# A change to a kernel

A Trainium2 kernel in raw Bass. Each change is traced through the code before it is run; then its result is given, and at the end why.

## The inputs

From the reference program:

~~~python
D_MODEL = 1024
BATCH = 1
SEQ = 256
DEPTH = 1
DEC_BATCH = 8
DEC_SEQ = 8
PAST_LEN = 2048
PAGE_SIZE = 128
N_META = 16
RET_HEADS = 4
RET_DK = D_MODEL // RET_HEADS
RET_DV = 2 * RET_DK
RET_CHUNK = 128
CONV_CH = D_MODEL
CONV_WIDTH = 31
N_EXPERTS = 16
N_GROUPS = 4
EXPERTS_PER_GROUP = N_EXPERTS // N_GROUPS
TOP_K = 2
D_EXPERT = D_MODEL
ROPE_BASE = 10000.0
LN_EPS = 1e-5
N_Q = RET_HEADS * RET_DK
N_K = RET_HEADS * RET_DK
N_V = RET_HEADS * RET_DV
N_G = RET_HEADS * RET_DV
N_GLU = 2 * CONV_CH
N_MERGE = 2 * D_MODEL
N_IN = N_Q + N_K + N_V + N_G + N_GLU + N_MERGE
SPLITS = (N_Q, N_Q + N_K, N_Q + N_K + N_V, N_Q + N_K + N_V + N_G,
          N_Q + N_K + N_V + N_G + CONV_CH, N_Q + N_K + N_V + N_G + N_GLU,
          N_Q + N_K + N_V + N_G + N_GLU + D_MODEL)
kernel_name = "retention_conformer_conv_grouped_moe_deepnorm_step"
_drawn_inputs = setup_inputs
def setup_inputs(seed: int = 0) -> dict:
    key = jax.random.key(seed)
    ks = jax.random.split(key, 24)
    f32 = jnp.float32
    beta = (8.0 * DEPTH) ** -0.25
    nrm = lambda k_, shp: jax.random.normal(k_, shp, dtype=f32)
    col_scale = jnp.ones((N_IN,), f32).at[N_Q + N_K:N_Q + N_K + N_V].set(beta)
    return {
        "x_prompt": nrm(ks[0], (BATCH, SEQ, D_MODEL)),
        "x_sample": nrm(ks[1], (DEC_BATCH, DEC_SEQ, D_MODEL)),
        "state_ret": 0.1 * nrm(ks[2], (DEPTH, DEC_BATCH, RET_HEADS, RET_DK, RET_DV)),
        "state_conv": 0.5 * nrm(ks[3], (DEPTH, DEC_BATCH, CONV_WIDTH - 1, CONV_CH)),
        "meta_tokens": nrm(ks[4], (N_META, D_MODEL)),
        "w_in": nrm(ks[5], (DEPTH, D_MODEL, N_IN)) * (D_MODEL ** -0.5) * col_scale,
        "b_in": 0.02 * nrm(ks[6], (DEPTH, N_IN)),
        "w_ret_o": nrm(ks[7], (DEPTH, N_V, D_MODEL)) * (N_V ** -0.5) * beta,
        "conv_w": nrm(ks[8], (DEPTH, CONV_WIDTH, CONV_CH)) * (CONV_WIDTH ** -0.5),
        "conv_b": 0.02 * nrm(ks[9], (DEPTH, CONV_CH)),
        "conv_ln_g": 1.0 + 0.02 * nrm(ks[10], (DEPTH, CONV_CH)),
        "conv_ln_b": 0.02 * nrm(ks[11], (DEPTH, CONV_CH)),
        "w_conv_o": nrm(ks[12], (DEPTH, CONV_CH, D_MODEL)) * (CONV_CH ** -0.5) * beta,
        "b_conv_o": 0.02 * nrm(ks[13], (DEPTH, D_MODEL)),
        "w_out": nrm(ks[14], (DEPTH, D_MODEL, D_MODEL)) * (D_MODEL ** -0.5) * beta,
        "ln1_g": 1.0 + 0.02 * nrm(ks[15], (DEPTH, D_MODEL)),
        "ln1_b": 0.02 * nrm(ks[16], (DEPTH, D_MODEL)),
        "ln2_g": 1.0 + 0.02 * nrm(ks[17], (DEPTH, D_MODEL)),
        "ln2_b": 0.02 * nrm(ks[18], (DEPTH, D_MODEL)),
        "w_router": nrm(ks[19], (D_MODEL, N_EXPERTS)) * (D_MODEL ** -0.5),
        "b_router": 0.01 * nrm(ks[20], (N_EXPERTS,)),
        "w_gate": nrm(ks[21], (DEPTH, N_EXPERTS, D_MODEL, D_EXPERT)) * (D_MODEL ** -0.5),
        "w_up": nrm(ks[22], (DEPTH, N_EXPERTS, D_MODEL, D_EXPERT)) * (D_MODEL ** -0.5),
        "w_down": nrm(ks[23], (DEPTH, N_EXPERTS, D_EXPERT, D_MODEL)) * (D_EXPERT ** -0.5) * beta,
    }
def setup_inputs(seed=0):
    import zlib
    import numpy as np
    out = dict(_drawn_inputs(seed))
    spreads = {}
    factors = {'conv_ln_g': 4.014,
     'conv_ln_b': 8.0,
     'b_conv_o': 3.886,
     'ln2_g': 8.191,
     'ln2_b': 8.308,
     'b_router': 2.851}
    for name, (base, spread) in spreads.items():
        noise = np.random.default_rng([zlib.crc32(name.encode()), seed]).standard_normal(out[name].shape)
        drawn = base * np.exp(spread * noise) if base else spread * noise
        out[name] = __import__('jax').numpy.asarray(drawn.astype(out[name].dtype))
    for name, factor in factors.items():
        out[name] = (out[name] * factor).astype(out[name].dtype)
    return out
~~~

## The kernel

This version passes the check below. Parts that the changes do not touch are left out, as marked.

~~~python
import numpy as np
import concourse.bass as bass
from concourse import mybir
from contextlib import ExitStack
D = 1024
KT = D // 128
H = 4
DK, DV = 256, 512
NB, NI = 8, 8
NS = NB * NI
NM, SEQ = 16, 256
NP = NM + SEQ
T = NS + NP
TT = 112
NT = T // TT
CW = 31
# ... lines 17 to 27 left out
HQ, HKP, HKS, HGAM, HS = 0, NS, NS + NT, NS + NT + NB, NS + NT + NB + 1
TB = {}
# ... lines 30 to 33 left out
    TB[_n] = (_at, _at + _w)
    _at += _w
TBW = _at
VUB, VUA, VG, VCB, VCW = 0, 2, 4, 8, 10
NV = VCW + 2 * CW
VQK = NV
NVQ = NV + 4
# ... lines 41 to 50 left out
def constants():
# ... lines 52 to 63 left out
    tab = np.zeros((128, TBW), f)
# ... lines 65 to 72 left out
    heads = np.zeros((128, H, HS))
    for h in range(H):
        lg = log_g[h]
        full = np.where(ok, np.exp(np.maximum(diff, 0) * lg) * scale, 0.0)
# ... lines 77 to 81 left out
        for r in range(2):
            mine = (seq[:TT] < NB) & (seq[:TT] // 4 == r)
# ... lines 84 to 87 left out
class Stage:
    def __init__(self, before, names, times=1):
        self.base = before.base + before.n * before.times if before else 0
        self.uses0 = before.uses_after() if before else [1] * 8
        self.n, self.times = len(names), times
        turn = list(before.turn) if before else [0, 0]
        self.at, self.bank, self.local = {}, {}, {}
# ... lines 95 to 106 left out
        self.turn = turn
# ... lines 108 to 113 left out
    def used(self, name, it=0):
        b = self.bank[name]
        return it * self.per[b] + (self.uses0[b] + self.local[name])
# ... lines 117 to 122 left out
def alone(eng, waits_met):
    eng.sem_inc(waits_met, 1)
class Units:
    def __init__(self, before, n, times, last, tail):
        self.base = before.base + before.n * before.times if before else 0
        self.n, self.times, self.last, self.tail = n, times, last, tail
    def idx(self, u, it=0):
        return it * self.n + (self.base + u)
def program(nc, x_prompt, x_sample, state_ret, state_conv, meta_tokens, w_in, b_in, w_ret_o, conv_w, conv_b,
# ... lines 132 to 137 left out
    ds = bass.ds
    W2 = TT * 2
    ctx = ExitStack()
    with ctx:
        base = [(nc.sbuf_base + 31) // 32 * 32]
        high = [0]
        def sb(name, shape, dt=f32):
            size = 4 * int(np.prod(shape[1:]))
            t = nc.alloc_sbuf_tensor_at(name, shape, dt, offset=base[0])
            base[0] += (size + 31) // 32 * 32
            high[0] = max(high[0], base[0])
            return t
        def sem(name):
            return ctx.enter_context(nc.semaphore(name))
        tab = sb("tab", [128, TBW])
        vec = sb("vec", [128, H, NVQ])
# ... lines 154 to 160 left out
        raw = sb("raw", [128, 2, 2048])
        hi = sb("hi", [128, 2, 2048], f32r)
        lo = sb("lo", [128, 2, 2048], f32r)
        cT = sb("cT", [128, KT, T])
        retT = sb("retT", [128, KT, T])
# ... lines 166 to 177 stand in the diff
        rt = sb("rt", [128, 4, T])
        v_tok = sb("v_tok", [TT, NT, DV])
        vb = sb("vb", [TT, DV])
        kdp = sb("kdp", [TT, NT, 256])
        kds_hi = sb("kds_hi", [TT, 2, 256], f32r)
        v_hi = sb("v_hi", [TT, DV], f32r)
# ... lines 184 to 190 stand in the diff
        base[0] -= 2 * 4 * 4 * T
        kds_lo = sb("kds_lo", [TT, 2, 256], f32r)
        v_lo = sb("v_lo", [TT, DV], f32r)
        assert base[0] <= after
        base[0] = after
        ps_out = sb("ps_out", [128, 2, DV])
        u_tok = sb("u_tok", [NS, 256])
        up_tok = sb("up_tok", [CW - 1, 256])
        stats = sb("stats", [TT, NT, 6])
        mv = sb("mv", [TT, NT, 2])
        rs = sb("rs", [TT, 2, NT])
        base[0] = phase
        x_in = sb("x_in", [TT, NT, D])
        vrows = sb("vrows", [NV, H, 128])
# ... lines 205 to 207 left out
        base[0] = phase
# ... lines 209 to 223 left out
        base[0] = persistent
# ... lines 225 to 243 left out
        base[0] = phase
# ... lines 245 to 248 left out
        base[0] = phase + 4 * NT * D
        yo = sb("yo", [CAP, 2, D])
        base[0] = phase + 2 * 4 * NT * D
# ... lines 252 to 255 left out
        base[0] = phase + 2 * 4 * NT * D
        y_back = sb("y_back", [TT, 2 * NT, D])
        base[0] = phase
        h_hi = sb("h_hi", [128, KT, T], f32r)
        h_lo = sb("h_lo", [128, KT, T], f32r)
        base[0] = phase + 2 * 4 * NT * D + DR * 8192
        x1T_hi = sb("x1T_hi", [128, KT, T], f32r)
        x1T_lo = sb("x1T_lo", [128, KT, T], f32r)
        assert base[0] <= phase + 2 * 4 * NT * D + MR * 8192 + 2 * 4 * D
        base[0] = shared - 4 * 2 * KT * CAP
        sgm = sb("sgm", [128, 2, 2, T])
        h_f = sb("h_f", [128, 2, T])
        assert base[0] <= phase
# ... lines 269 to 280 stand in the diff
        VAR = Stage(GATE1, ["Pvar"])
        GATE2 = Stage(VAR, ["Fmc0", "Fmc1", "Fmr0", "Fmr1"], 2)
        CONV = Stage(GATE2, ["Fc0", "Fc1", "Fc2", "Fc3"], 2)
        WOUT = Stage(CONV, [x for n in range(2) for x in [f"-wp{n}{t}" for t in range(NT)] + [f"Pw{n}{t}" for t in range(NT)]])
# ... lines 285 to 288 left out
        def expert_groups(p, following):
            return ([f"-g{p}0a", f"Fg{p}0", f"-u{p}0a", f"Fu{p}0", f"-g{p}1a", f"Fg{p}1", f"Pht{p}0"]
                    + [f"Pxt{p}{j}" for j in range(2)] * following + [f"-u{p}1a", f"Fu{p}1", f"-d{p}0a", f"Pht{p}1", f"-d{p}1a",
                       f"Pd{p}0", f"Pd{p}1"])
# ... lines 293 to 299 stand in the diff
        NORMS = 2 * H
        U_MOE = Units(None, 12, NE, [f"{x}{2 * j + 1}" for j in range(4) for x in "gu"] + ["dp02", "d02", "dp12", "d12"], [3, 3])
        def unit_groups(p):
            return [f"g{p}0a", f"g{p}0", f"u{p}0a", f"u{p}0", f"g{p}1a", f"g{p}1", f"u{p}1a", f"u{p}1",
                    f"d{p}0a", f"d{p}1a", f"d{p}0", f"d{p}1"]
        U_PAIR = Units(None, 24, NE // 2, unit_groups(0) + unit_groups(1), None)
        LEAD, MLEAD = 2, MR
        group_done = sem("group_done")
        evac = [sem(f"evac{i}") for i in range(8)]
        raw_full = [sem(f"raw_full{i}") for i in range(2)]
        hi_ready, lo_ready = sem("hi_ready"), sem("lo_ready")
        mraw_full = [sem(f"mraw_full{i}") for i in range(MR)]
        mhi_ready, mlo_ready = sem("mhi_ready"), sem("mlo_ready")
        s_tab, s_x, s_rows, s_xhi = sem("s_tab"), sem("s_x"), sem("s_rows"), sem("s_xhi")
# ... lines 314 to 320 stand in the diff
        kds_ready, v_ready, vhi_ready, vlo_ready = (sem(n) for n in ("kds_ready", "v_ready", "vhi_ready", "vlo_ready"))
        conv_done = sem("conv_done")
        rv_ready, rstd_done = sem("rv_ready"), sem("rstd_done")
        dve_step = sem("dve_step")
# ... lines 325 to 343 left out
        waits_met = sem("waits_met")
# ... lines 345 to 352 left out
        def T_view(t, slot):
            return t[:, slot, :].rearrange("p (k n) -> p k n", k=4)
        def seqs(ap):
            return ap[:, 0:128].rearrange("p (c r i) -> p c r i", c=4, i=NI)[:, :, 0:2, :]
        def windows(c):
            return W[:, c, :].rearrange("p (n w) -> p n w", n=NW)
# ... lines 359 to 368 left out
        def _(sp):
            sp.sem_inc(lo_ready, LEAD)
            sp.sem_inc(mlo_ready, MLEAD)
            for i in range(8):
                sp.sem_inc(evac[i], 1)
            sp.dma_start(tab[:], tables).then_inc(s_tab, 16)
            for b in range(NB):
                sp.dma_start(x_in[place(b):place(b) + NI, 0, :], x_sample[b]).then_inc(s_x, 16)
# ... lines 377 to 382 left out
            def unit(units, u, it, parts, view=F_view):
                c = units.idx(u, it)
                at_least(sp, lo_ready, c - 1 + LEAD)
                alone(sp, waits_met)
                slot = u % 2
                for a, b, src in parts:
                    sp.dma_start(view(raw, slot)[:, :, a:b], src).then_inc(raw_full[slot], 16)
# ... lines 390 to 407 left out
            def pair_unit(v, it):
# ... lines 409 to 415 left out
                src = w[0][ds(e, 1)].rearrange("e (t p) n -> p (e t) n", p=128)
# ... lines 417 to 431 left out
            with sp.Else():
                for i in range(MR):
                    sp.wait_ge(mraw_full[i], 16)
                with sp.Fori(0, NE) as e:
                    for u in range(12):
# ... lines 437 to 440 left out
                        if u < 8:
                            src = (w_gate, w_up)[u % 2][0][ds(e, 1)].rearrange("e (t p) n -> p (e t) n", p=128)
                            sp.dma_start(F_view(mraw, slot_), src[:, :, 256 * (u // 2):256 * (u // 2) + 256]).then_inc(mraw_full[slot_], 16)
                        else:
                            n, half = divmod(u - 8, 2)
                            src = w_down[0][ds(e, 1)].rearrange("e (t p) n -> p (e t) n", p=128)
# ... lines 447 to 467 left out
        def _(pool):
            def rows(dst, src):
# ... lines 470 to 604 left out
        def _(pe):
            def group(stage, name, it, mms, begin=True, m=128, n=512):
                for out, a, b, s, e in mms:
                    i = pe.matmul(out, a, b, start=s, stop=e)
                i.then_inc(group_done, 1)
            def room(stage, name, it):
                at_least(pe, evac[stage.bank[name]], stage.used(name, it))
            def split_ready(units, u, it):
                pe.wait_ge(lo_ready, units.idx(u, it) + (1 + LEAD))
            def three(out, w_h, w_l, x_h, x_l, first, last):
                return [(out, w_h, x_h, first, False), (out, w_h, x_l, False, False), (out, w_l, x_h, False, last)]
            def f_group(stage, name, it, wh, wl, cols, xh, xl, kts=KT):
                room(stage, name, it)
                out = bank[stage.bank[name]][:, 0:T]
                mms = []
                for k in range(kts):
                    mms += three(out, wh[:, k, cols], wl[:, k, cols], xh[:, k, :], xl[:, k, :], k == 0, k == kts - 1)
                group(stage, name, it, mms)
# ... lines 623 to 636 left out
            def turn(stage, name, it, parts):
                room(stage, name, it)
                alone(pe, waits_met)
                for out, in_, n in parts:
                    i = pe.transpose(out, in_, ident[0:n, 0:n])
                i.then_inc(group_done, 1)
# ... lines 643 to 714 left out
            pe.wait_ge(s_tab, 16)
# ... lines 716 to 728 left out
            for n in [f"xt{i}" for i in range(6)]:
                pe.wait_ge(evac[PRE.bank[n]], PRE.used(n) + 1)
            for h in range(H):
                for u, name in enumerate(("ub", "ua", "q", "k")):
# ... lines 733 to 739 left out
                    for m in range(2):
                        cols = slice(m * 128, (m + 1) * 128) if u < 2 else slice(m, 256, 2)
                        f_group(HEAD, f"{name}{m}", h, wh, wl, cols, xT_hi, xT_lo)
                pe.wait_ge(stream_ready, h * 2 + 2)
# ... lines 744 to 762 left out
                for j in range(2):
                    u = 6 + j
                    split_ready(U_HEAD, u, h)
                    for m in range(2):
                        f_group(HEAD, f"g{2 * j + m}", h, F_view(hi, u % 2), F_view(lo, u % 2), slice(m * 128, (m + 1) * 128), xT_hi, xT_lo)
                    if j == 0:
                        scores(2)
# ... lines 770 to 776 stand in the diff
                    mms = [(out, att[:, ATT_AT[i] + (t - i) * TT:ATT_AT[i] + (t - i + 1) * TT], v_tok[:, i, :], i == 0, i == t)
                           for i in range(t + 1)]
                    if t == 0:
                        for a, l, r, s, e in mms:
                            pe.matmul(a, l, r, start=s, stop=e)
# ... lines 782 to 784 left out
                        for r in range(2):
                            for p in range(2):
                                for c in range(4):
                                    i = pe.matmul(bank[HEAD.bank[name]][32 * c:32 * c + QC, :], qdiag[:, p, c + 4 * r, :], st[:, c + 4 * r, p, :],
                                                  start=False, stop=(r == 1 and p == 1), skip_group_check=True)
# ... lines 790 to 823 stand in the diff
                    for m in range(2):
                        f_group(stage, f"{name}{m}", j, F_view(hi, u), F_view(lo, u), slice(m * 128, (m + 1) * 128), xT_hi, xT_lo)
            gates(GATE, 0, 0)
            pe.wait_ge(conv_done, 1)
            ones = tab[:, TB["mean"][0]:TB["mean"][1]]
            pe.wait_ge(evac[HEAD.bank["wr7"]], HEAD.used("wr7", H - 1) + 1)
            room(MEAN, "mean", 0)
# ... lines 831 to 848 left out
            def router(t):
                for n in (2 * t, 2 * t + 1):
                    pe.wait_ge(evac[X1T.bank[f"xt{n}"]], X1T.used(f"xt{n}") + 1)
# ... lines 852 to 870 left out
            last.then_inc(group_done, 1)
# ... lines 872 to 876 left out
        def split_hi(act, units, stage, u, it, R, RH, src, dst, full, ready, used=0):
            slot, hslot = u % R, u % RH
            act.wait_ge(full[slot], (it * (units.n // R) + ((units.base + u) // R + 1 + used)) * 16)
            if u >= RH:
                act.wait_ge(group_done, stage.done(units.last[u - RH], it))
            else:
                act.wait_ge(group_done, stage.start(it) - sum(units.tail[:RH - 1 - u]))
            act.activation(dst[:, hslot, :], src[:, slot, :], ACT.Copy).then_inc(ready, 1)
        def split_lo(dve, units, u, it, R, RH, src, h, l, hready, lready):
            dve.wait_ge(hready, units.idx(u, it) + 1)
            dve.tensor_tensor(l[:, u % RH, :], src[:, u % R, :], h[:, u % RH, :].bitcast(f32), ALU.subtract).then_inc(lready, 1)
        def took(stage, name, it=0):
            return evac[stage.bank[name]], stage.used(name, it) + 1
        @block.scalar
        def _(act):
# ... lines 892 to 895 left out
            def full(stage, name, it=0):
                act.wait_ge(group_done, stage.done(name, it))
                return bank[stage.bank[name]], evac[stage.bank[name]]
            for i in range(6):
                b, e = full(PRE, f"xt{i}")
                t, j = divmod(i, 2)
                act.activation(xT_hi[:, 4 * j:4 * j + 4, t * TT:(t + 1) * TT], b[:, 0:4 * TT].rearrange("p (k n) -> p k n", k=4), ACT.Copy).then_inc(s_xhi, 1)
            b, e = full(PRE, "vec")
            act.activation(vec[:, :, 0:NV], b[:, 0:H * NV].rearrange("p (h n) -> p h n", h=H), ACT.Copy).then_inc(e, 1)
            b, e = full(PRE, "bqk")
            for p in range(2):
                i = act.activation(vec[:, :, VQK:VQK + 4].rearrange("p h (q r) -> p r q h", r=2)[:, p],
                                   b[:, 8 * p:8 * p + 8].rearrange("p (q h) -> p q h", q=2), ACT.Copy)
            i.then_inc(e, 1)
            b, e = full(PRE, "vec2")
# ... lines 911 to 924 stand in the diff
                for c in range(2):
                    act.wait_ge(*took(HEAD, f"ua{c}", h))
                    act.activation(us[:, c, :].rearrange("p (r c i) -> p c r i", r=2, c=4), seq_windows(c)[:, :, :, CW - 1:WW], ACT.Copy)
                    act.activation(E[:, c, CW - 1:CW - 1 + 48].rearrange("p (c r i) -> p c r i", c=3, r=2), early_windows(c)[:, :, :, CW - 1:WW], ACT.Copy)
                    act.activation(E[:, c, CW - 1 + 48:EXT].rearrange("p (n i) -> p n i", i=NI), windows(c)[:, 14:NW, CW - 1:WW], ACT.Copy).then_inc(stream_ready, 1)
                    act.wait_ge(stream_ready, h * 2 + (c + 1))
                    act.activation(early_windows(c)[:, :, :, 0:CW - 1], prompt_windows(c, 0, 6).rearrange("p (c r) w -> p c r w", c=3), ACT.Copy)
                    act.activation(windows(c)[:, 14:NW, 0:CW - 1], prompt_windows(c, 6, 34), ACT.Copy).then_inc(windows_ready, 1)
# ... lines 933 to 936 left out
                act.activation(u_tok[:, :], b[0:NS, 0:256], ACT.Copy).then_inc(e, 1)
                b, e = full(HEAD, "uP", h)
                act.activation(up_tok[:, :], b[0:CW - 1, 0:256], ACT.Copy).then_inc(e, 1)
# ... lines 940 to 948 left out
                act.activation(kdp[:, 2, :], b[0:TT, 0:256], ACT.Copy, scale=hs[0:TT, HKP + 2:HKP + 3]).then_inc(e, 1)
                act.wait_ge(v_ready, h + 1)
                act.activation(v_hi[:, :], v_tok[:, 0, :], ACT.Copy).then_inc(vhi_ready, 1)
                act.wait_ge(rope_ready, h * 4 + 4)
                for j in range(2):
                    for m in range(2 * j, 2 * j + 2):
# ... lines 955 to 969 stand in the diff
                act.wait_ge(rv_ready, NORMS + 1)
                act.activation(rstd_c[:, :], rstd_c[:, :], ACT.Sqrt).then_inc(rstd_done, 1)
                for k in range(KT):
                    act.wait_ge(cn_ready, k + 1)
                    act.activation(cT[:, k, :], cT[:, k, :], ACT.Silu, scale=vec2[:, V2["lng"] + k:V2["lng"] + k + 1],
                                   bias=vec2[:, V2["lnb"] + k:V2["lnb"] + k + 1]).then_inc(csilu_ready, 1)
            def gates(stage, it, j, between=None):
                for u, (name, g) in enumerate((("mc", gc), ("mr", gr))):
# ... lines 978 to 984 left out
                    act.wait_ge(raw_full[slot], 16 * ((U_GATE.base + 2 * j + 2 + u) // 2 + 1))
                    act.activation(hi[:, slot, :], raw[:, slot, :], ACT.Copy).then_inc(hi_ready, 1)
            gates(GATE, 0, 0)
            act.wait_ge(csub_ready, 8)
            act.activation(csq[:, :, :], cT[:, :, :], ACT.Square).then_inc(csq_ready, 1)
# ... lines 990 to 992 left out
            act.wait_ge(head_stored, H + 1)
            act.activation(c_hi[:, :, :], cT[:, :, :], ACT.Copy).then_inc(chi_ready, 1)
            gates(GATE2, 1, 3)
            for j in range(2):
# ... lines 997 to 999 left out
                act.activation(m_hi[:, 4 * j:4 * j + 4, :], gc[:, 4 * j:4 * j + 4, :], ACT.Copy).then_inc(mhi_done, 1)
            S(U_WOUT, WOUT, 2, 0)
            S(U_WOUT, WOUT, 3, 0)
            for t in range(NT):
                act.wait_ge(rv_ready, NORMS + 2 + t)
                act.activation(lnmv[:, t, 3:4], lnmv[:, t, 2:3], ACT.Sqrt).then_inc(rstd_done, 1)
                for j in range(2):
                    b, e = full(X1T, f"xt{2 * t + j}")
                    act.activation(x1T_f[:, 4 * j:4 * j + 4, t * TT:(t + 1) * TT], b[:, 0:4 * TT].rearrange("p (k n) -> p k n", k=4), ACT.Copy).then_inc(e, 1)
# ... lines 1009 to 1011 left out
            with act.If(act.value_load(most_i[0:1, 0:1], min_val=0, max_val=T) <= CAP):
                def hi_of(v, stage, it, wit):
                    act.wait_ge(mraw_full[v % MR], (wit * (24 // MR) + (v // MR + 1)) * 16)
                    if v >= MH:
                        act.wait_ge(group_done, stage.done(U_PAIR.last[v - MH], it))
                    elif stage is not FIRST:
                        act.wait_ge(group_done, stage.start(it))
                    act.activation(mhi[:, v % MH, :], mraw[:, v % MR, :], ACT.Copy).then_inc(mhi_ready, 1)
                def turned_hi(stage, name, it, dst, ready):
                    b, e = full(stage, name, it)
                    act.activation(dst, b[:, 0:4 * CAP].rearrange("p (k n) -> p k n", k=4), ACT.Copy).then_inc(ready, 1)
# ... lines 1023 to 1025 left out
                def expert(stage, p, it, wit, following):
                    v = 12 * p
                    for u in range(2, 14):
# ... lines 1029 to 1032 left out
                        if u == 7:
                            act.wait_ge(*took(stage, f"u{p}0", it))
# ... lines 1035 to 1042 left out
                    for n in range(2):
                        b, e = full(stage, f"d{p}{n}", it)
                        act.activation(yo[:, p, 512 * n:512 * n + 512], b[0:CAP, :], ACT.Copy).then_inc(e, 1)
# ... lines 1046 to 1054 left out
            with act.Else():
                for i in range(MR):
                    act.wait_ge(mraw_full[i], 16)
                for i in range(6):
                    t, j = divmod(i, 2)
                    act.activation(x1T_hi[:, 4 * j:4 * j + 4, t * TT:(t + 1) * TT], x1T_f[:, 4 * j:4 * j + 4, t * TT:(t + 1) * TT], ACT.Copy).then_inc(x1hi_ready, 1)
                with act.Fori(0, NE) as e_:
                    for u in range(14):
# ... lines 1063 to 1072 left out
                        else:
                            for m in range(2):
                                act.wait_ge(*took(MOE, f"u{2 * j + m}", e_))
                            act.activation(h_hi[:, 2 * j:2 * j + 2, :], h_f[:, :, :], ACT.Copy).then_inc(hhi_ready, 1)
            for t in range(NT):
                act.wait_ge(rv_ready, NORMS + 2 + NT + t)
                act.activation(mmv[:, t, 3:4], mmv[:, t, 2:3], ACT.Sqrt).then_inc(rstd_done, 1)
        @block.vector
        def _(dve):
            step = {"base": 0, "it": 0, "n": 0, "local": 0, "sem": dve_step}
            def count(ins):
                ins.then_inc(step["sem"], 1)
                step["local"] += 1
                return step["it"] * step["n"] + (step["base"] + step["local"])
            def link(ins):
                dve.wait_ge(step["sem"], count(ins))
# ... lines 1089 to 1093 left out
            def L(units, u, it):
                split_lo(dve, units, u, it, 2, 2, raw, hi, lo, hi_ready, lo_ready)
            def LM(u, it):
                split_lo(dve, U_MOE, u, it, DR, MH, mraw, mhi, mlo, mhi_ready, mlo_ready)
            def full(stage, name, it=0):
                dve.wait_ge(group_done, stage.done(name, it))
                return bank[stage.bank[name]], evac[stage.bank[name]]
# ... lines 1101 to 1105 left out
            for i in range(6):
                b, e = full(PRE, f"xt{i}")
                t, j = divmod(i, 2)
                a = (slice(None), slice(4 * j, 4 * j + 4), slice(t * TT, (t + 1) * TT))
                dve.wait_ge(s_xhi, i + 1)
                dve.tensor_tensor(xT_lo[a], b[:, 0:4 * TT].rearrange("p (k n) -> p k n", k=4), xT_hi[a].bitcast(f32), ALU.subtract).then_inc(e, 1)
            dve.wait_ge(s_tab, 16)
# ... lines 1113 to 1139 stand in the diff
                    bias = hv[:, VUA + c:VUA + c + 1]
                    dve.scalar_tensor_tensor(windows(c)[:, :, CW - 1:WW], b[:, 0:T].rearrange("p (n i) -> p n i", i=NI), bias,
                                             sub[:, c, :].rearrange("p (n i) -> p n i", i=NI), ALU.add, ALU.mult).then_inc(e, 1)
                L(U_HEAD, 3, h)
                cos, sin = tab[:, TB["cos"][0]:TB["cos"][1]], tab[:, TB["sin"][0]:TB["sin"][1]]
                for n, (name, r) in enumerate((("q", qr), ("k", kr))):
                    for m, (f0, f1) in enumerate(((cos, sin), (sin, cos))):
                        b, e = full(HEAD, f"{name}{m}", h)
                        bias = hv[:, VQK + 2 * n + m:VQK + 2 * n + m + 1]
                        dve.scalar_tensor_tensor(rt[:, 2 * m, :], b[:, 0:T], bias, f0, ALU.add, ALU.mult)
                        dve.scalar_tensor_tensor(rt[:, 2 * m + 1, :], b[:, 0:T], bias, f1, ALU.add, ALU.mult).then_inc(e, 1)
                    for m in range(2):
                        dve.wait_ge(*took(HEAD, f"{name}{m}", h))
                    dve.tensor_tensor(r[:, 0, :], rt[:, 0, :], rt[:, 2, :], ALU.subtract).then_inc(rope_ready, 1)
# ... lines 1154 to 1177 stand in the diff
                for s in range(2):
                    i = dve.scalar_tensor_tensor(kds_lo[:, s, :], b[0:TT, 0:256], hs[0:TT, HKS + s:HKS + s + 1],
                                                 kds_hi[:, s, :].bitcast(f32), ALU.mult, ALU.subtract)
                i.then_inc(e, 1)
                dve.wait_ge(dec_full, h * 16 + 16)
                def decayed(t):
                    b, e = full(HEAD, f"att{t}", h)
                    a = slice(ATT_AT[t], ATT_AT[t] + ATT_W[t])
                    dve.tensor_tensor(att[:, a], b[0:TT, 0:ATT_W[t]], dec[:, a], ALU.mult).then_inc(e, 1)
                decayed(0)
# ... lines 1188 to 1236 stand in the diff
            dve.wait_ge(csub_ready, KT)
            dve.sem_inc(e, 1)
            for v in range(4, 6):
                L(U_GATE, v, 0)
            b, e = full(VAR, "var")
            dve.tensor_scalar(rstd_c[:, :], b[:, 0:T], EPS, None, ALU.add).then_inc(e, 1)
            dve.wait_ge(*took(VAR, "var"))
            dve.reciprocal(rstd_c[:, :], rstd_c[:, :]).then_inc(rv_ready, 1)
            L(U_GATE, 6, 0)
            dve.wait_ge(rstd_done, NORMS + 1)
            for k in range(KT):
                dve.tensor_tensor(cT[:, k, :], cT[:, k, :], rstd_c[:, :], ALU.mult).then_inc(cn_ready, 1)
            L(U_GATE, 7, 0)
            dve.wait_ge(chi_ready, 1)
            dve.tensor_tensor(c_lo[:, :, :], cT[:, :, :], c_hi[:, :, :].bitcast(f32), ALU.subtract).then_inc(clo_ready, 1)
            L(U_CONV, 0, 0)
            L(U_CONV, 1, 0)
            for n in ("mc0", "mc1", "mr0", "mr1"):
                dve.wait_ge(*took(GATE2, n, 1))
            link(dve.tensor_tensor(retT[:, :, :], retT[:, :, :], gr[:, :, :], ALU.mult))
            for j in range(2):
                for u in range(2):
                    for m in range(2):
                        k = 4 * j + 2 * u + m
                        b, e = full(CONV, f"c{2 * u + m}", j)
                        dve.scalar_tensor_tensor(gc[:, k, :], b[:, 0:T], vec2[:, V2["bco"] + k:V2["bco"] + k + 1], gc[:, k, :], ALU.add, ALU.mult).then_inc(e, 1)
                    L(U_CONV, 2 + u, j)
                for m in range(4):
                    dve.wait_ge(*took(CONV, f"c{m}", j))
                ks = slice(4 * j, 4 * j + 4)
                dve.tensor_tensor(gc[:, ks, :], gc[:, ks, :], retT[:, ks, :], ALU.add).then_inc(mf_ready, 1)
                dve.wait_ge(mf_ready, j + 1)
                dve.wait_ge(mhi_done, j + 1)
                dve.tensor_tensor(m_lo[:, ks, :], gc[:, ks, :], m_hi[:, ks, :].bitcast(f32), ALU.subtract).then_inc(mlo_done, 1)
# ... lines 1271 to 1274 left out
            def layernorm(x, t, bc, mst_, mmv_, k, ready):
# ... lines 1276 to 1280 left out
                dve.wait_ge(rstd_done, k + t + 1)
# ... lines 1282 to 1288 left out
                dve.tensor_tensor(x[:, t, :], x[:, t, :], bc[:, 1, :], ALU.add).then_inc(ready, 1)
            for n in range(2):
                for t in range(NT):
                    b, e = full(WOUT, f"w{n}{t}")
                    cols = slice(512 * n, 512 * n + 512)
                    dve.scalar_tensor_tensor(x1[:, t, cols], x_tok[:, t, cols], ALPHA, b[0:TT, :], ALU.mult, ALU.add).then_inc(e, 1)
                    if n:
                        for q in range(2):
                            dve.wait_ge(*took(WOUT, f"w{q}{t}"))
# ... lines 1298 to 1302 left out
            for t in range(NT):
                b, e = full(X1T, f"log{t}")
                dve.tensor_tensor(gt[:, 0, t, :], b[0:TT, 0:NE], br_bc[:, :], ALU.add).then_inc(e, 1)
# ... lines 1306 to 1473 left out
~~~

## The check

Each version is built for the chip and then run in the instruction-level simulator with its race detector on. The run must end, and the outputs must be finite and agree with the reference within bounds. A version can fail by a data race, a semaphore race, a deadlock, NaN or inf, wrong values, a read of memory that it has not written, or a refusal by the build. The simulator fills memory that was never written with NaN and refuses most reads of bytes that still belong to an earlier tile.

## Change 1, to the kernel above

~~~diff
--- before.py
+++ after.py
@@ -166,12 +166,10 @@
         phase = base[0]
         st = sb("st", [128, NB, 2, DV])
         W = sb("W", [128, 2, NW * WW])
-        hv = sb("hv", [128, NVQ])
         dec = sb("dec", [TT, sum(ATT_W)])
         E = sb("E", [128, 2, EXT])
         us = sb("us", [128, 2, NS])
         hist = sb("hist", [120, 2, 256])
-        hs = sb("hs", [128, HS])
         sub = sb("sub", [128, 2, T])
         qr = sb("qr", [128, 2, T])
         kr = sb("kr", [128, 2, T])
@@ -184,7 +182,6 @@
         att = sb("att", [TT, sum(ATT_W)])
         qdiag = sb("qdiag", [128, 2, NB, QC])
         o_tok = sb("o_tok", [TT, NT, DV])
-        sg_f = sb("sg_f", [128, 4, TT])
         sg_hi = sb("sg_hi", [128, 4, T], f32r)
         sg_lo = sb("sg_lo", [128, 4, T], f32r)
         after = base[0]
@@ -269,12 +266,18 @@
         assert high[0] <= nc.sbuf_usable_end, (high[0], nc.sbuf_usable_end)
         bank = [ctx.enter_context(nc.psum_tensor(f"bank{i}", [128, 512], f32)) for i in range(8)]
         ident = tab[:, TB["ident"][0]:TB["ident"][1]]
+        def strips(n):
+            return [c + 4 * (n // 2) for c in range(4)], n % 2
+        def strip_names(n):
+            seqs_, p = strips(n)
+            return [f"Pst{b}{p}" for b in seqs_]
         PRE = Stage(None, [f"Pxt{i}" for i in range(6)] + ["Pvec", "Pbqk", "Pvec2"])
         HEAD = Stage(PRE, ["Fub0", "Fub1", "Fua0", "Fua1", "Phist0", "Phist1", "Fq0", "Fq1", "Fk0", "Fk1",
                            "PuS", "PuP", "-vp0", "-vp1", "-vp2", "Pv0", "Pv1", "Pv2", "Pkt0", "Pkt1",
-                           "Patt0", "Patt1", "Fg0", "Fg1", "Patt2", "Fg2", "Fg3", "Po0", "Po1", "Po2"]
-                     + [f"Pst{c + 4 * r}{p}" for r in range(2) for p in range(2) for c in range(4)]
-                     + [f"PoT{i}" for i in range(NT)] + ["Pps0", "Pps1"] + [f"Fwr{m}" for m in range(8)], H)
+                           "Patt0", "Patt1", "Fg0", "Fg1", "Patt2", "Fg2", "Fg3", "Po2", "Po1", "Po0",
+                           "PoT2", "PoT1", "Pps0", "PoT0", "Pps1"]
+                     + ["Fwr0"] + strip_names(0) + ["Fwr1", "Fwr2"] + strip_names(1) + ["Fwr3", "Fwr4"] + strip_names(2)
+                     + ["Fwr5", "Fwr6"] + strip_names(3) + ["Fwr7"], H)
         GATE = Stage(HEAD, ["Fmc0", "Fmc1", "Fmr0", "Fmr1"])
         MEAN = Stage(GATE, ["Pmean"])
         GATE1 = Stage(MEAN, ["Fmc0", "Fmc1", "Fmr0", "Fmr1"])
@@ -293,7 +296,7 @@
         FIRST = Stage(X1T, ["Pxt0", "Pxt1"])
         PAIR = Stage(FIRST, expert_groups(0, 1) + expert_groups(1, 1), NE // 2 - 1)
         LAST = Stage(PAIR, expert_groups(0, 1) + expert_groups(1, 0))
-        U_HEAD = Units(None, 10, H, ["ub1", "ua1", "q1", "k1", "vp2", "v2", "g1", "g3", "wr3", "wr7"], [4])
+        U_HEAD = Units(None, 10, H, ["ub1", "ua1", "q1", "k1", "vp2", "v2", "g1", "g3", "wr3", "wr7"], [12])
         U_GATE = Units(U_HEAD, 2, 4, ["mc1", "mr1"], [2])
         U_CONV = Units(U_GATE, 2, 2, ["c1", "c3"], [2])
         U_WOUT = Units(U_CONV, 4, 1, ["wp02", "w02", "wp12", "w12"], [2])
@@ -314,7 +317,7 @@
         st_full = [sem(f"st_full{b}") for b in range(NB)]
         st_out = [sem(f"st_out{b}") for b in range(NB)]
         dec_full, hist_full, vb_full = sem("dec_full"), sem("hist_full"), sem("vb_full")
-        hv_ready, stream_ready, windows_ready = (sem(n) for n in ("hv_ready", "stream_ready", "windows_ready"))
+        stream_ready, windows_ready, taps_done = (sem(n) for n in ("stream_ready", "windows_ready", "taps_done"))
         rope_ready, qdiag_ready = sem("rope_ready"), sem("qdiag_ready")
         sghi_ready, sglo_ready = sem("sghi_ready"), sem("sglo_ready")
         out_sem, ps_stored, u_stored = sem("out_sem"), sem("ps_stored"), sem("u_stored")
@@ -770,7 +773,7 @@
                 for t in range(NT):
                     pe.wait_ge(evac[HEAD.bank[f"v{t}"]], HEAD.used(f"v{t}", h) + 1)
                     pe.wait_ge(evac[HEAD.bank[f"att{t}"]], HEAD.used(f"att{t}", h) + 1)
-                for t in range(NT):
+                for t in (2, 1, 0):
                     name = f"o{t}"
                     room(HEAD, name, h)
                     out = bank[HEAD.bank[name]][0:TT, :]
@@ -790,34 +793,52 @@
                         i.then_inc(group_done, 1)
                     else:
                         group(HEAD, name, h, mms)
-                pe.wait_ge(vlo_ready, h + 1)
+                def o_turn(t):
+                    pe.wait_ge(evac[HEAD.bank[f"o{t}"]], HEAD.used(f"o{t}", h) + 1)
+                    b = bank[HEAD.bank[f"oT{t}"]]
+                    turn(HEAD, f"oT{t}", h, [(b[:, j * TT:(j + 1) * TT], o_tok[:, t, j * 128:(j + 1) * 128], TT) for j in range(4)])
+                def prompt_state(p):
+                    name = f"ps{p}"
+                    room(HEAD, name, h)
+                    group(HEAD, name, h, [(bank[HEAD.bank[name]][:, :], kdp[:, t, p * 128:(p + 1) * 128], v_tok[:, t, :], t == 0, t == NT - 1) for t in range(NT)])
+                def update(n):
+                    mine, p = strips(n)
+                    cols = slice(p * 128, (p + 1) * 128)
+                    for b in mine:
+                        room(HEAD, f"st{b}{p}", h)
+                    for k, (a, v) in enumerate(((kds_hi, v_hi), (kds_hi, v_lo), (kds_lo, v_hi))):
+                        for b in mine:
+                            rows = slice(32 * (b % 4), min(32 * (b % 4) + 32, TT))
+                            i = pe.matmul(bank[HEAD.bank[f"st{b}{p}"]][:, :], a[rows, b // 4, cols], v[rows, :], start=k == 0, stop=k == 2)
+                            if k == 2:
+                                i.then_inc(group_done, 1)
+                def wr(m):
+                    f_group(HEAD, f"wr{m}", h, T_view(hi, m // 4), T_view(lo, m // 4), slice(m % 4 * 128, (m % 4 + 1) * 128), sg_hi, sg_lo, 4)
+                o_turn(2)
+                o_turn(1)
                 pe.wait_ge(evac[HEAD.bank["kt0"]], HEAD.used("kt0", h) + 1)
                 pe.wait_ge(evac[HEAD.bank["kt1"]], HEAD.used("kt1", h) + 1)
                 alone(pe, waits_met)
-                for r in range(2):
-                    for p in range(2):
-                        cols = slice(p * 128, (p + 1) * 128)
-                        for c in range(4):
-                            room(HEAD, f"st{c + 4 * r}{p}", h)
-                        for n, (a, v) in enumerate(((kds_hi, v_hi), (kds_hi, v_lo), (kds_lo, v_hi))):
-                            for c in range(4):
-                                rows = slice(32 * c, min(32 * c + 32, TT))
-                                i = pe.matmul(bank[HEAD.bank[f"st{c + 4 * r}{p}"]][:, :], a[rows, r, cols], v[rows, :], start=n == 0, stop=n == 2)
-                                if n == 2:
-                                    i.then_inc(group_done, 1)
-                for t in range(NT):
-                    pe.wait_ge(evac[HEAD.bank[f"o{t}"]], HEAD.used(f"o{t}", h) + 1)
-                    b = bank[HEAD.bank[f"oT{t}"]]
-                    turn(HEAD, f"oT{t}", h, [(b[:, j * TT:(j + 1) * TT], o_tok[:, t, j * 128:(j + 1) * 128], TT) for j in range(4)])
-                for p in range(2):
-                    name = f"ps{p}"
-                    room(HEAD, name, h)
-                    group(HEAD, name, h, [(bank[HEAD.bank[name]][:, :], kdp[:, t, p * 128:(p + 1) * 128], v_tok[:, t, :], t == 0, t == NT - 1) for t in range(NT)])
+                prompt_state(0)
+                o_turn(0)
+                prompt_state(1)
                 pe.wait_ge(sglo_ready, h * NT + NT)
-                for j in range(2):
-                    split_ready(U_HEAD, 8 + j, h)
-                    for m in range(4):
-                        f_group(HEAD, f"wr{4 * j + m}", h, T_view(hi, j), T_view(lo, j), slice(m * 128, (m + 1) * 128), sg_hi, sg_lo, 4)
+                split_ready(U_HEAD, 8, h)
+                wr(0)
+                pe.wait_ge(vlo_ready, h + 1)
+                alone(pe, waits_met)
+                update(0)
+                wr(1)
+                wr(2)
+                update(1)
+                wr(3)
+                split_ready(U_HEAD, 9, h)
+                wr(4)
+                update(2)
+                wr(5)
+                wr(6)
+                update(3)
+                wr(7)
             def gates(stage, first, j):
                 for u, name in enumerate(("mc", "mr")):
                     split_ready(U_GATE, u + 2 * first, j)
@@ -911,14 +932,23 @@
             act.activation(vec2[:, :], b[:, 0:40], ACT.Copy).then_inc(e, 1)
             act.wait_ge(raw_full[0], 16)
             act.activation(hi[:, 0, :], raw[:, 0, :], ACT.Copy).then_inc(hi_ready, 1)
+            act.wait_ge(*took(PRE, "vec"))
+            act.wait_ge(*took(PRE, "bqk"))
+            act.wait_ge(s_tab, 16)
             for h in range(H):
+                hv = vec[:, h, :]
+                hs = tab[:, TB["heads"][0] + h * HS:TB["heads"][0] + (h + 1) * HS]
                 S(U_HEAD, HEAD, 1, h)
-                act.wait_ge(hv_ready, h * 2 + 2)
+                if h:
+                    for c in range(2):
+                        act.wait_ge(*took(HEAD, f"ua{c}", h - 1))
                 for c in range(2):
                     b, e = full(HEAD, f"ub{c}", h)
                     act.activation(sub[:, c, :], b[:, 0:T], ACT.Sigmoid, bias=hv[:, VUB + c:VUB + c + 1]).then_inc(e, 1)
                 S(U_HEAD, HEAD, 2, h)
                 S(U_HEAD, HEAD, 3, h)
+                if h:
+                    act.wait_ge(taps_done, h)
                 for c in range(2):
                     b, e = full(HEAD, f"hist{c}", h)
                     act.activation(seq_windows(c)[:, :, :, 0:CW - 1], b[:, 0:240].rearrange("p (r c w) -> p c r w", r=2, c=4), ACT.Copy).then_inc(e, 1)
@@ -955,15 +985,21 @@
                         b, e = full(HEAD, f"g{m}", h)
                         act.activation(rt[:, m, :], b[:, 0:T], ACT.Silu, bias=hv[:, VG + m:VG + m + 1]).then_inc(e, 1)
                     S(U_HEAD, HEAD, 8 + j, h)
-                for n, tt in enumerate((slice(0, 2), slice(2, 3))):
+                for n, tt in enumerate((slice(1, 3), slice(0, 1))):
                     act.wait_ge(rv_ready, h * 2 + (n + 1))
                     act.activation(rs[:, 1, tt], rs[:, 0, tt], ACT.Sqrt).then_inc(rstd_done, 1)
-                for t in range(NT):
+                def sg_high(t):
+                    cols = slice(t * TT, (t + 1) * TT)
                     act.wait_ge(*took(HEAD, f"oT{t}", h))
-                    act.activation(sg_hi[:, :, t * TT:(t + 1) * TT], sg_f[:, :, :], ACT.Copy).then_inc(sghi_ready, 1)
-                for p in range(2):
+                    act.activation(sg_hi[:, :, cols], rt[:, :, cols], ACT.Copy).then_inc(sghi_ready, 1)
+                def prompt_out(p):
                     b, e = full(HEAD, f"ps{p}", h)
                     act.activation(ps_out[:, p, :], b[:, :], ACT.Copy).then_inc(e, 1)
+                sg_high(2)
+                sg_high(1)
+                prompt_out(0)
+                sg_high(0)
+                prompt_out(1)
                 S(U_HEAD, HEAD, 10, h)
             S(U_GATE, GATE, 1, 0)
             def normalised():
@@ -1113,27 +1149,33 @@
             for n in ("vec", "bqk", "vec2"):
                 dve.wait_ge(*took(PRE, n))
             dve.wait_ge(dve_step, 3)
-            conv_last = [None]
-            def conv(c, h, w0, w1):
-                out = cT[:, h * 2 + c, :].rearrange("p (n i) -> p n i", i=NI)
+            conv_last = [None, None]
+            def conv(h, w0, w1):
                 for w in range(w0, w1):
-                    tap = hv[:, VCW + c * CW + w:VCW + c * CW + w + 1]
-                    src = windows(c)[:, :, w:w + NI]
-                    if w == 0:
-                        ins = dve.tensor_scalar(out, src, tap, hv[:, VCB + c:VCB + c + 1], ALU.mult, ALU.add)
-                    else:
-                        dve.wait_ge(dve_step, conv_last[0])
-                        ins = dve.scalar_tensor_tensor(out, src, tap, out, ALU.mult, ALU.add)
-                    conv_last[0] = count(ins)
+                    for c in range(2):
+                        out = cT[:, h * 2 + c, :].rearrange("p (n i) -> p n i", i=NI)
+                        tap = vec[:, h, VCW + c * CW + w:VCW + c * CW + w + 1]
+                        src = windows(c)[:, :, w:w + NI]
+                        if w == 0:
+                            ins = dve.tensor_scalar(out, src, tap, vec[:, h, VCB + c:VCB + c + 1], ALU.mult, ALU.add)
+                        else:
+                            dve.wait_ge(dve_step, conv_last[c])
+                            ins = dve.scalar_tensor_tensor(out, src, tap, out, ALU.mult, ALU.add)
+                        conv_last[c] = count(ins)
                 if w1 == CW:
-                    dve.wait_ge(dve_step, conv_last[0])
+                    for c in range(2):
+                        dve.wait_ge(dve_step, conv_last[c])
+                    dve.sem_inc(taps_done, 1)
             L(U_HEAD, 0, 0)
             for h in range(H):
-                dve.tensor_copy(hv[:, :], vec[:, ds(h, 1), :].rearrange("p a n -> p (a n)")).then_inc(hv_ready, 1)
-                dve.tensor_copy(hs[:, :], tab[:, ds(h * HS + TB["heads"][0], HS)]).then_inc(hv_ready, 1)
-                dve.wait_ge(hv_ready, h * 2 + 2)
-                for u in (1, 2):
-                    L(U_HEAD, u, h)
+                hv = vec[:, h, :]
+                hs = tab[:, TB["heads"][0] + h * HS:TB["heads"][0] + (h + 1) * HS]
+                L(U_HEAD, 1, h)
+                if h:
+                    conv(h - 1, 23, 29)
+                L(U_HEAD, 2, h)
+                if h:
+                    conv(h - 1, 29, CW)
                 for c in range(2):
                     b, e = full(HEAD, f"ua{c}", h)
                     dve.wait_ge(*took(HEAD, f"ub{c}", h))
@@ -1154,24 +1196,28 @@
                     dve.tensor_tensor(r[:, 1, :], rt[:, 1, :], rt[:, 3, :], ALU.add).then_inc(rope_ready, 1)
                     dve.wait_ge(rope_ready, h * 4 + (2 * n + 2))
                     L(U_HEAD, 4 + n, h)
+                    if n == 0:
+                        dve.wait_ge(windows_ready, h * 2 + 2)
+                        conv(h, 0, 2)
                 for p in range(2):
                     for r in range(2):
                         i = dve.tensor_tensor(qdiag[:, p, 4 * r:4 * r + 4, NI * r:NI * r + NI], seqs(qr[:, p, :])[:, :, r, :],
                                               hs[:, HQ:HQ + 32].rearrange("p (b i) -> p b i", b=4), ALU.mult)
                     i.then_inc(qdiag_ready, 1)
-                for c in range(2):
-                    dve.wait_ge(*took(HEAD, f"hist{c}", h))
-                    dve.wait_ge(*took(HEAD, f"ua{c}", h))
-                dve.wait_ge(windows_ready, h * 2 + 2)
-                conv(0, h, 0, 12)
+                conv(h, 2, 8)
                 L(U_HEAD, 6, h)
                 dve.wait_ge(vb_full, h * 16 + 16)
                 for t in range(NT):
                     b, e = full(HEAD, f"v{t}", h)
                     dve.tensor_tensor(v_tok[:, t, :], b[0:TT, :], vb[:, :], ALU.add).then_inc(e, 1)
-                dve.wait_ge(*took(HEAD, "v0", h))
-                dve.sem_inc(v_ready, 1)
-                conv(0, h, 12, 18)
+                    if t == 0:
+                        conv(h, 8, 9)
+                    elif t == 1:
+                        conv(h, 9, 11)
+                    else:
+                        dve.wait_ge(*took(HEAD, "v0", h))
+                        dve.sem_inc(v_ready, 1)
+                conv(h, 11, 12)
                 L(U_HEAD, 7, h)
                 dve.wait_ge(kds_ready, h + 1)
                 b, e = full(HEAD, "kt0", h)
@@ -1188,49 +1234,73 @@
                 decayed(1)
                 dve.wait_ge(vhi_ready, h + 1)
                 dve.tensor_tensor(v_lo[:, :], v_tok[:, 0, :], v_hi[:, :].bitcast(f32), ALU.subtract).then_inc(vlo_ready, 1)
-                conv(0, h, 18, 23)
+                conv(h, 12, 15)
                 decayed(2)
-                conv(0, h, 23, CW)
+                conv(h, 15, 16)
                 L(U_HEAD, 8, h)
-                conv(1, h, 0, 15)
+                conv(h, 16, 22)
                 L(U_HEAD, 9, h)
-                for n, ts in enumerate(((0, 1), (2,))):
+                def moments(ts, tt):
                     for t in ts:
                         b, e = full(HEAD, f"o{t}", h)
                         link(dve.bn_stats(stats[:, t, :], b[0:TT, :]))
                         alone(dve, waits_met)
                         link(dve.bn_aggr(mv[:, t, :], stats[:, t, :]))
-                    tt = slice(ts[0], ts[-1] + 1)
                     link(dve.tensor_scalar(rs[:, 0, tt], mv[:, tt, 1], EPS, None, ALU.add))
                     dve.reciprocal(rs[:, 0, tt], rs[:, 0, tt]).then_inc(rv_ready, 1)
-                    dve.wait_ge(rstd_done, h * 2 + (n + 1))
-                    for t in ts:
-                        b, e = full(HEAD, f"o{t}", h)
-                        dve.tensor_scalar(o_tok[:, t, :], b[0:TT, :], mv[:, t, 0:1], rs[:, 1, t:t + 1], ALU.subtract, ALU.mult).then_inc(e, 1)
-                for r in range(2):
-                    for p in range(2):
-                        for s in range(4 * r, 4 * r + 4):
-                            b, e = full(HEAD, f"st{s}{p}", h)
-                            dve.scalar_tensor_tensor(st[:, s, p, :], st[:, s, p, :], hs[:, HGAM:HGAM + 1], b[:, :], ALU.mult, ALU.add).then_inc(e, 1)
+                def normal(t):
+                    b, e = full(HEAD, f"o{t}", h)
+                    dve.tensor_scalar(o_tok[:, t, :], b[0:TT, :], mv[:, t, 0:1], rs[:, 1, t:t + 1], ALU.subtract, ALU.mult).then_inc(e, 1)
+                def gated(t):
+                    cols = slice(t * TT, (t + 1) * TT)
+                    b, e = full(HEAD, f"oT{t}", h)
+                    dve.tensor_tensor(rt[:, :, cols], b[:, 0:4 * TT].rearrange("p (j n) -> p j n", j=4), rt[:, :, cols], ALU.mult).then_inc(e, 1)
+                def sg_low(n, t):
+                    cols = slice(t * TT, (t + 1) * TT)
+                    dve.wait_ge(sghi_ready, h * NT + n + 1)
+                    dve.tensor_tensor(sg_lo[:, :, cols], rt[:, :, cols], sg_hi[:, :, cols].bitcast(f32), ALU.subtract).then_inc(sglo_ready, 1)
+                moments((2, 1), slice(1, 3))
+                conv(h, 22, 23)
+                dve.wait_ge(rstd_done, h * 2 + 1)
+                normal(2)
+                normal(1)
+                moments((0,), slice(0, 1))
                 for m in range(4):
                     dve.wait_ge(*took(HEAD, f"g{m}", h))
-                for t in range(NT):
-                    cols = slice(t * TT, (t + 1) * TT)
-                    b, e = full(HEAD, f"oT{t}", h)
-                    dve.tensor_tensor(sg_f[:, :, :], b[:, 0:4 * TT].rearrange("p (j n) -> p j n", j=4), rt[:, :, cols], ALU.mult).then_inc(e, 1)
-                    dve.wait_ge(sghi_ready, h * NT + (t + 1))
-                    dve.tensor_tensor(sg_lo[:, :, cols], sg_f[:, :, :], sg_hi[:, :, cols].bitcast(f32), ALU.subtract).then_inc(sglo_ready, 1)
-                    dve.wait_ge(sglo_ready, h * NT + (t + 1))
-                for m in range(8):
-                    b, e = full(HEAD, f"wr{m}", h)
-                    dve.tensor_tensor(retT[:, m, :], b[:, 0:T], retT[:, m, :], ALU.add).then_inc(e, 1)
-                    conv(1, h, 15 + 2 * m, min(17 + 2 * m, CW))
-                    if m == 4:
-                        L(U_HEAD, 10, h)
+                gated(2)
+                gated(1)
+                dve.wait_ge(rstd_done, h * 2 + 2)
+                normal(0)
+                sg_low(0, 2)
+                sg_low(1, 1)
+                gated(0)
+                sg_low(2, 0)
+                def add_ret(*ms):
+                    for m in ms:
+                        b, e = full(HEAD, f"wr{m}", h)
+                        dve.tensor_tensor(retT[:, m, :], b[:, 0:T], retT[:, m, :], ALU.add).then_inc(e, 1)
+                def new_state(n):
+                    mine, p = strips(n)
+                    for s in mine:
+                        b, e = full(HEAD, f"st{s}{p}", h)
+                        dve.scalar_tensor_tensor(st[:, s, p, :], st[:, s, p, :], hs[:, HGAM:HGAM + 1], b[:, :], ALU.mult, ALU.add).then_inc(e, 1)
+                add_ret(0)
+                new_state(0)
+                add_ret(1, 2)
+                new_state(1)
+                add_ret(3, 4)
+                L(U_HEAD, 10, h)
+                new_state(2)
+                add_ret(5, 6)
+                new_state(3)
+                add_ret(7)
                 dve.wait_ge(*took(HEAD, "wr7", h))
+            L(U_GATE, 1, 0)
+            conv(H - 1, 23, 29)
+            L(U_GATE, 2, 0)
+            conv(H - 1, 29, CW)
             dve.sem_inc(conv_done, 1)
-            for v in range(1, 4):
-                L(U_GATE, v, 0)
+            L(U_GATE, 3, 0)
             b, e = full(MEAN, "mean")
             for k in range(KT):
                 dve.tensor_tensor(cT[:, k, :], cT[:, k, :], b[:, 0:T], ALU.subtract).then_inc(csub_ready, 1)
~~~

### Trace

1. Diff in order.
 - SBUF: `hv`, `hs` and `sg_f` go; `sg_hi`, `sg_lo` and the overlay below them stay.
 - Names: `strips(n)` is added; HEAD is reordered to o2,o1,o0, oT2,oT1,ps0,oT0,ps1, then wr and st interleaved. U_HEAD tail goes from 4 to 12.
 - Semaphores: `hv_ready` goes, `taps_done` comes.
 - PE: o order reversed; oT and ps come before the state updates; updates interleave with wr.
 - ACT: hv and hs become views; waits on `ua` of h-1 and on `taps_done`; sg_hi is taken from `rt`.
 - DVE: both conv channels interleave and spill into the next head; `gated` works in place in `rt`; new order of wr and st evacuation; conv tail before `conv_done`.

2. Views. `hv = vec[:, h, :]` is written by ACT at PRE "vec" and "bqk". ACT now waits on `took(PRE, "vec")` and `"bqk"`, and DVE waits on the same. `hs` is a slice of `tab`, covered by `s_tab` at 16 on ACT and DVE. Each name has a writer before its first read.

3. Tail. Unit 0 of head h+1 reuses slot 0, last read by unit 8, whose last group is wr3. Groups after wr3 are wr4, four st, wr5, wr6, four st, wr7: 1+4+2+4+1 = 12. `[12]` matches the names.

4. Does PE issue groups in the name order? PE runs o2,o1,o0, `o_turn(2)`, `o_turn(1)`, `prompt_state(0)`, `o_turn(0)`, `prompt_state(1)`, wr0, update(0), wr1, wr2, update(1), wr3, wr4, update(2), wr5, wr6, update(3), wr7. HEAD lists exactly this. strips(0) = b 0..3, p 0; strips(1) = b 0..3, p 1; strips(2) = b 4..7, p 0; strips(3) = b 4..7, p 1. In `update`, `b // 4` and `b % 4` give the former r and c.

5. W reuse. The taps of h-1 finish at `conv(h - 1, 29, CW)`, which waits on both `conv_last` values and then does `dve.sem_inc(taps_done, 1)`. ACT waits on `taps_done` h before writing the history windows; DVE writes its own window columns after the same waits. Can this lock? DVE reaches those taps after L 1 and L 2, and ACT issues S 1, 2 and 3 before its `taps_done` wait. S 3 needs ua1 of head h, whose split is L 1, ahead of the taps. No cycle follows. `sub` is guarded for h>0 by `took(HEAD, f"ua{c}", h - 1)`.

6. The removed DVE waits on hist and ua before conv: ACT waits on `took ua`, writes hist earlier in its strict FIFO, then raises `windows_ready`; DVE waits at `h * 2 + 2` before `conv(h, 0, 2)`. Those writes are covered.

7. conv dependencies. Tap w of channel c waits on `conv_last[c]`, set by the previous tap of that channel. At w=0 cT is overwritten with no earlier value needed. All 31 taps run: 2+6+1+2+1+3+1+6+1 = 23, then 6, then 2.

8. `rt` in place. `gated(t)` multiplies `rt[:, :, cols]` after the g waits; ACT copies the result into sg_hi after `took oT{t}`; `sg_low(n, t)` waits on `h * NT + n + 1`. ACT's order 2,1,0 matches n = 0,1,2. Rope of h+1 overwrites `rt` only after DVE has passed the third sghi wait. The dependence is held by semaphores.

9. Norms. ACT's first Sqrt covers slice 1:3 and its second 0:1, matching `moments((2, 1), slice(1, 3))` and `moments((0,), slice(0, 1))`; the `rstd_done` waits are h*2+1 and h*2+2. Both Sqrts precede sg_high, and DVE produces both rv_ready counts before anything that needs sg_high. No deadlock.

10. Overlay. After `sg_lo` the code has `after = base[0]` and then `base[0] -= 2 * 4 * 4 * T`. With T = 336, each of sg_hi and sg_lo is 4*336*4 = 5376 bytes, a multiple of 32; the subtraction is 10752. So `kds_lo` starts at the first byte of `sg_hi`. `kds_lo` takes 2*256*4 = 2048 bytes and `v_lo` 512*4 = 2048, bytes 0..4095 of sg_hi on partitions 0..111. Removing `sg_f` shifts all of them together and leaves the overlap.

11. Did the old order respect it? Formerly PE read kds_lo and v_lo in the state matmuls before issuing any oT transpose, and ACT wrote sg_hi only after oT was taken. The lows were dead by then.

12. New order, h = 0: DVE writes kds_lo, then v_lo, then later `gated(2)`. ACT `sg_high(2)` writes sg_hi columns 224..335 of all four j; `sg_high(1)` columns 112..223; `sg_high(0)` columns 0..111. Row j starts at byte 1344*j, so together they fill bytes 0..5375, including all of 0..4095. PE then waits on `sglo_ready, h * NT + NT`, which implies all three sg_hi writes, runs wr(0), and only then `update(0)` with `(kds_hi, v_lo)` and `(kds_lo, v_hi)`.

13. Could `vlo_ready` rescue it? It was raised before the moments and says only that v_lo was once written. No line rewrites kds_lo or v_lo between sg_high and the updates. So v_lo, meant to hold small rounding remainders, holds gated normalised outputs, and kds_lo likewise.

14. Which failure class? kds_lo and v_lo writes precede `gated` on DVE, ACT waits on that, and PE waits on sglo_ready after ACT. Every conflicting access is ordered, so no race is needed. The bytes are written and finite, so neither NaN nor unwritten memory follows. PE contracts kds_hi with order-one values, and `new_state` adds that to every state in every head. wr is unharmed, since nothing writes the lows between sg_hi and wr7. kds_lo of h+1 comes after wr7 of h.

15. Remaining places. Bank choice is left out; evacuation order on DVE follows the PE order for wr and st, and the four rooms of each update refer to earlier evacuations. The gate buffers' placement against W, and the pool's stores, are also left out. At the end, L 1 and L 2 of U_GATE need only gates issued before PE's `conv_done` wait, so no cycle appears.

16. Weighing: the one fault found is certain on every schedule. The correction operands of the state update are overwritten by sg_hi before PE reads them, with all accesses ordered. The run should end, with the sample retention state finite and far off.

Verdict before the run: it gives wrong values (chance of passing: 4 in 100).

### Result

The version read memory that it had not written, or went out of bounds.

~~~text
RuntimeError: Attempt to read data for sbuf tensor v_lo_83 (id: 40) accessed memory that's potentially conflicting with
  - sg_hi_80 (line 146, 
~~~

## Trying a fix

Steps 10 to 13 found this overlay: `v_lo_83` (id 40) shares bytes with `sg_hi_80`, now written before `update` reads them. The simulator refuses that read, so no wrong values come out. Line 146 is `sb`'s allocation for `sg_hi`; the message is cut after it.

~~~diff
--- before.py
+++ after.py
@@ -171,4 +171,5 @@
         us = sb("us", [128, 2, NS])
         hist = sb("hist", [120, 2, 256])
+        sub_at = base[0]
         sub = sb("sub", [128, 2, T])
         qr = sb("qr", [128, 2, T])
@@ -183,11 +184,11 @@
         qdiag = sb("qdiag", [128, 2, NB, QC])
         o_tok = sb("o_tok", [TT, NT, DV])
+        kds_lo = sb("kds_lo", [TT, 2, 256], f32r)
         sg_hi = sb("sg_hi", [128, 4, T], f32r)
         sg_lo = sb("sg_lo", [128, 4, T], f32r)
         after = base[0]
-        base[0] -= 2 * 4 * 4 * T
-        kds_lo = sb("kds_lo", [TT, 2, 256], f32r)
+        base[0] = sub_at
         v_lo = sb("v_lo", [TT, DV], f32r)
-        assert base[0] <= after
+        assert base[0] <= sub_at + 2 * 4 * T
         base[0] = after
         ps_out = sb("ps_out", [128, 2, DV])
~~~

`kds_lo` takes 2048 of the 2432 bytes freed by `hv`, `hs` and `sg_f`. `v_lo` fits in `sub`'s 2688 bytes: `windows_ready` closes `sub`'s reads before `v_lo` is written, and the next `ub` groups follow every `update` before `sub` is rewritten. The retention layout stays below its former size. The main risk is a hidden fault, such as the late convolution taps meeting gate buffers whose placement is left out. Passing is moderately likely. Chance of passing: 66 in 100.

The patched version passed the check.

The pass confirms that separating the lows from `sg_hi` cures the fault under this check; the patched version was not run on a chip. No wait and no order is added, and the change's new sequence stays whole. What is given up is most of the freed 2432 bytes, and `v_lo` now depends on `sub` being dead. The placements of `kds_lo` and `v_lo` were not tested separately. That nothing else reads `sub` after `windows_ready` is read from the printed lines alone; the left-out lines, the pool's among them, could not be checked.

## Why change 1 failed

The stated check supplies the rule: most reads of bytes that still belong to an earlier tile are refused. Before the change, PE issued all state matmuls ahead of any `turn(HEAD, f"oT{t}", ...)`, and ACT writes `sg_hi` only after `took(HEAD, f"oT{t}", h)`. That order kept `sg_hi` from overwriting the lows before they were read. A chip would be harmed too (not run): by the code, the matmuls would read gated outputs in place of remainders.

The trace in hindsight. Steps 10 to 13 reached the real cause, and their sizes recount correctly. The error is in step 14: "The bytes are written and finite, so neither NaN nor unwritten memory follows." It assumed that written bytes may be read under any tile's name, so ownership was not tested beside order and content.

`v_lo` and `sg_hi` are separate calls of `sb` over the same bytes, and the last writer before `update(0)` is ACT through `sg_hi`. Step 16 forecast that "The run should end"; it stops instead at a read of `v_lo`, before any comparison with the reference. The wrong values of step 16 are what the code implies for a chip, not what this check reports first. The trace named no second fault, and the patched version showed none.

To carry over. When a change moves readers later, or writers earlier, in a kernel with hand-placed overlays, find the last tile written over each operand's bytes before the read. If it is another tile, this check refuses most such reads, even when they are ordered and the bytes are finite.
